# A change to a kernel

A Trainium2 kernel in raw Bass. Each change is traced through the code before it is run; then its result is given, and at the end why.

## The inputs

From the reference program:

~~~python
D_MODEL = 1024
BATCH = 1
SEQ = 1024
DEPTH = 2
N_META = 16
D_MIX = 1024
FOURIER_HEADS = 4
FOURIER_HEAD_DIM = 64
D_FOURIER = FOURIER_HEADS * FOURIER_HEAD_DIM
POOL_WINDOWS = (2, 4, 8, 16)
N_POOL_GROUPS = 4
POOL_GROUP_DIM = 64
D_POOL = N_POOL_GROUPS * POOL_GROUP_DIM
MLA_HEADS = 4
QK_NOPE_DIM = 128
QK_ROPE_DIM = 64
V_HEAD_DIM = 128
D_ATTN = MLA_HEADS * V_HEAD_DIM
Q_LORA_RANK = 384
KV_LORA_RANK = 256
ROPE_THETA = 10000.0
QUERY_BLOCK = 128
NORM_EPS = 1e-6
IN_SIZES = (D_FOURIER, D_FOURIER, D_POOL, D_POOL, Q_LORA_RANK, KV_LORA_RANK, QK_ROPE_DIM, D_ATTN)
D_IN = 2 * D_FOURIER + 2 * D_POOL + Q_LORA_RANK + KV_LORA_RANK + QK_ROPE_DIM + D_ATTN
DEPTH_2 = 1
PLE_DIM = 256
N_BRANCHES = 4
BRANCH_WIDTH = D_MODEL // 4
HEAD_DIM = 64
N_HEADS = BRANCH_WIDTH // HEAD_DIM
S5_GROUP_CH = 16
S5_GROUPS = BRANCH_WIDTH // S5_GROUP_CH
S5_STATE = 64
RWKV_DECAY_LORA = 64
RWKV_AAA_LORA = 64
RWKV_GATE_LORA = 128
D_FF = 4 * D_MODEL
QBLOCK = 128
LN_EPS = 1e-5
def setup_inputs(seed=0):
    out = dict(first_inputs(seed))
    for name, value in second_inputs(seed + 1).items():
        if name != "x":
            out[name + "_2"] = value
    return out
def setup_inputs(seed=0):
    import zlib
    import numpy as np
    out = dict(_drawn_inputs(seed))
    spreads = {}
    factors = {'q_norm_w': 3.501, 'kv_norm_w': 2.747}
    for name, (base, spread) in spreads.items():
        noise = np.random.default_rng([zlib.crc32(name.encode()), seed]).standard_normal(out[name].shape)
        drawn = base * np.exp(spread * noise) if base else spread * noise
        out[name] = __import__('jax').numpy.asarray(drawn.astype(out[name].dtype))
    for name, factor in factors.items():
        out[name] = (out[name] * factor).astype(out[name].dtype)
    return out
~~~

## The kernel

This version passes the check below. Parts that the changes do not touch are left out, as marked.

~~~python
from contextlib import ExitStack, contextmanager
from functools import partial
import math
import numpy as np
import concourse.bass as bass
from concourse import mybir
F32 = mybir.dt.float32
I32 = mybir.dt.int32
FR = mybir.dt.float32r
ACT = mybir.ActivationFunctionType
ALU = mybir.AluOpType
AX = mybir.AxisListType.X
P = 128
# ... lines 14 to 34 left out
F_IN, P_IN, CKV, CQ, KR, F_GATE, P_GATE, A_GATE = 0, 2, 4, 6, 9, 10, 12, 14
# ... lines 36 to 42 left out
        self.psum = ctx.enter_context(nc.psum_tensor("psum", [P, 8, 512], F32))
# ... lines 44 to 101 left out
        rows, m, cols = key
# ... lines 103 to 107 left out
        self.rows, self.last = rows, last
# ... lines 109 to 113 left out
        self.core, self.tiles, self.taken = core, tiles, 0
# ... lines 115 to 143 left out
    def product(self, g, k, acc, hi, lo, nch, ch, kt=KT):
        nc = self.core.nc
        for part, (w, x) in enumerate(((self.hi, hi), (self.hi, lo), (self.lo, hi))):
# ... lines 147 to 150 left out
def gemm(core, n, hi, lo, nch, ch, evac, src, rows, total, sq, coming, ahead, taken, heads):
# ... lines 152 to 155 left out
    with core.phase("x_hi", "x_lo", "squared", "totalled", "next_in") as \
            (block, x_hi, x_lo, squared, totalled, next_in):
        part = FirstTile(core, g0, acc[g0 % 2], hi, lo, nch, ch, src, x_hi, x_lo)
# ... lines 159 to 165 left out
        def _(sp):
            for dst, source in coming:
                sp.dma_start(dst, source).then_inc(next_in, 16)
# ... lines 169 to 212 left out
class FirstTile:
    def __init__(self, core, g, acc, hi, lo, nch, ch, src, x_hi, x_lo):
        self.core, self.g, self.acc, self.hi, self.lo, self.nch, self.ch = core, g, acc, hi, lo, nch, ch
        self.src, self.x_hi, self.x_lo = src, x_hi, x_lo
        self.done = 0
# ... lines 218 to 232 left out
    def scalar(self, act, pieces):
        for n in pieces:
            k, cols = self.pieces[n]
            self.core.nc.scalar.activation(self.hi(k)[:, cols], self.src(k)[:, cols], ACT.Copy).then_inc(self.x_hi, 1)
# ... lines 237 to 242 left out
class ScaledProducts:
    AHEAD = 4
    def __init__(self, core, n, hi, lo, src, scale, nch, ch, r, r_cols, rows, sq, follows):
        self.core, self.n, self.hi, self.lo, self.src, self.scale = core, n, hi, lo, src, scale
        self.nch, self.ch, self.r, self.r_cols = nch, ch, r, r_cols
        self.rows, self.sq = rows, sq
# ... lines 249 to 252 left out
    def begin(self, semaphores):
        (self.x_hi, self.x_lo, self.h_squared, self.h_totalled, self.sums_done, self.var_ready,
         self.r_ready) = semaphores
        self.g0 = self.core.weights.take(self.n)
        self.acc = [self.core.psum[:, 3 * b:3 * b + self.nch, 0:self.ch] for b in range(2)]
    def sync(self, sp, up_to=None, first=0):
# ... lines 259 to 287 left out
    def scalar_start(self, act, ready):
        for k in range(KT):
            ready(act, k)
            self.core.nc.scalar.activation(self.hi(k), self.src(k), ACT.Copy, scale=self.scale(k)).then_inc(self.x_hi, 1)
# ... lines 292 to 300 left out
        self.core.nc.vector.scalar_tensor_tensor(out=self.lo(k), in0=self.src(k), scalar=self.scale(k),
                                                 in1=self.hi(k).bitcast(F32), op0=ALU.mult, op1=ALU.subtract) \
# ... lines 303 to 338 left out
    def vector_tile(self, dve, m, dst, scale=1.0):
# ... lines 340 to 351 left out
def input_products(core, io, slots, more, hi, lo, h, vecs, r, tmp, ones, coming, comes_first, follows):
# ... lines 353 to 358 left out
    with core.phase(*x.SEMAPHORES, "squared", "totalled", "csums_done", "cvar_ready", "cr_ready", "c_normed",
                    "next_in", "row_step", "counts_in0", "counts_in1") as (block, *sems):
        squared, totalled, csums_done, cvar_ready, cr_ready, c_normed, next_in, row_step = sems[len(x.SEMAPHORES):-2]
        rows = InputRows(core, core.nc.vector, slots, more, row_step, sems[-2:])
        ready = comes_first(x, *sems[:len(x.SEMAPHORES)])
        @block.sync
        def _(sp):
            if x.g0:
                sp.wait_ge(core.weights.tile_done, x.g0)
            for dst, source in coming:
                sp.dma_start(dst, source).then_inc(next_in, 16)
# ... lines 370 to 483 left out
class PairedProducts:
# ... lines 485 to 492 left out
        self.core, self.io, self.hi, self.lo, self.w = core, io, hi, lo, core.weights
# ... lines 494 to 501 left out
        self.slots, self.before, last = [], [], {}
# ... lines 503 to 507 left out
    def begin(self, rows, scale, r, wait_plain, semaphores):
        self.rows, self.scale, self.r, self.wait_plain = rows, scale, r, wait_plain
        (pw_in0, pw_in1, self.w_sums, self.w_hi_done, self.w_lo_done, self.scaled, self.t_sums, self.t_hi_done,
         self.t_lo_done, self.done, self.copied, self.step, *self.stored) = semaphores
# ... lines 512 to 535 left out
    def quarter_free(self, eng, p, i):
        u = 4 * p + i
        if u >= 6:
            eng.wait_ge(self.stored[u % 6], 16 * (u // 6))
# ... lines 540 to 545 left out
    def store(self, sp, p, i, step):
# ... lines 547 to 549 left out
        sp.dma_start(self.io["proj2"][m][:, cols], self.quarter(p, i)).then_inc(self.stored[(4 * p + i) % 6], 16)
    def all_stored(self, eng):
        uses = 4 * self.n
        for n in range(6):
            eng.wait_ge(self.stored[n], 16 * ((uses - n + 5) // 6))
# ... lines 555 to 565 left out
    def scalar_weight(self, act, x):
# ... lines 567 to 571 left out
        if self.before[x] is not None:
            act.wait_ge(self.done, self.before[x] + 1)
        self.core.nc.scalar.activation(self.ring(self.w.hi, x), self.source(x), ACT.Copy).then_inc(self.w_hi_done, 1)
    def scalar_copy(self, act, p):
        act.wait_ge(self.done, 7 * p + 1)
# ... lines 577 to 586 left out
    def tensor_pair(self, pe, p):
        nc = self.core.nc
        for j in range(7):
# ... lines 590 to 597 left out
            dst = self.core.psum[:, self.bank(p, j), :]
# ... lines 599 to 608 left out
            last.then_inc(self.done, 1)
# ... lines 610 to 644 left out
    def vector_add(self, dve, p, j, dst, src):
        dve.wait_ge(self.done, 7 * p + j + 1)
# ... lines 647 to 652 left out
        self.core.nc.vector.scalar_tensor_tensor(out=self.quarter(p, i), in0=self.quarter(p, i), scalar=scale, in1=self.r[:, cols],
                                                 op0=ALU.mult, op1=ALU.mult).then_inc(self.step, 1)
    def vector_first(self, dve, p):
        before = self.STEPS * p
# ... lines 657 to 666 left out
        before = self.STEPS * p
# ... lines 668 to 679 left out
def branch_products(core, io, hi, lo, stage, sq, h_all, vecs, r, ones, pairs, s5, coming, comes_first):
# ... lines 681 to 687 left out
    with core.phase(*x.SEMAPHORES, "stored0", "stored1", "h_normed", "h_stored", "next_in", *PairedProducts.SEMAPHORES,
# ... lines 689 to 694 left out
        stored = [stored0, stored1]
# ... lines 696 to 700 left out
        def _(sp):
            sp.wait_ge(w.tile_done, g0)
            for dst, source in coming:
                sp.dma_start(dst, source).then_inc(next_in, 16)
# ... lines 705 to 729 left out
        def _(pool):
# ... lines 731 to 734 left out
            pool.wait_ge(pairs.done, max(n for n in range(7 * pairs.n)
# ... lines 736 to 744 left out
        def _(act):
            def store(m):
                x.wait_read_out(act, m)
                act.dma_start(io["proj2"][PLAIN2[m]], stage[:, m % 2, :]).then_inc(stored[m % 2], 16)
# ... lines 749 to 766 left out
            for b in range(2):
                act.wait_ge(stored[b], 16 * ((plain + 1 - b) // 2))
# ... lines 769 to 774 left out
            act.wait_ge(pairs.done, 7 * (pairs.n - 1) + pairs.S3 + 1)
# ... lines 776 to 778 left out
        def _(dve):
            def tile(m):
                if m >= 2:
                    dve.wait_ge(stored[m % 2], 16 * (m // 2))
# ... lines 783 to 838 left out
class BranchesEnded:
    def __init__(self, pairs, stored_rows, h_stored):
        self.pairs, self.stored_rows, self.h_stored = pairs, stored_rows, h_stored
    def stored(self, eng):
        for b in range(2):
            eng.wait_ge(self.stored_rows[b], 16 * ((len(PLAIN2) + 1 - b) // 2))
        self.pairs.all_stored(eng)
    def h_kept(self, eng):
        eng.wait_ge(self.h_stored, 16 * KT)
    def multiplied(self, eng):
        eng.wait_ge(self.pairs.done, 7 * self.pairs.n)
    def read_out(self, eng):
        eng.wait_ge(self.pairs.step, self.pairs.STEPS * self.pairs.n)
class GateTiles:
    def __init__(self, core, io, hi, lo, r, stage):
        self.core, self.io, self.hi, self.lo, self.r, self.stage = core, io, hi, lo, r, stage
# ... lines 855 to 858 left out
        self.stored = [core.sem("gate_stored0"), core.sem("gate_stored1")]
# ... lines 860 to 883 left out
    def vector(self, dve):
# ... lines 885 to 891 left out
        if x >= 2:
            dve.wait_ge(self.stored[c], 16 * t)
# ... lines 894 to 897 left out
    def sync(self, sp, tiles):
        w = self.core.weights
        for t in range(self.half_stored // 2, self.half_stored // 2 + tiles):
# ... lines 901 to 903 left out
            sp.dma_start(self.io["gates_kept"][t, :, 0:CH2], self.stage[:, 0, :]).then_inc(self.stored[0], 16)
            sp.wait_ge(w.acc_free[g % 2], g // 2 + 1)
            sp.dma_start(self.io["gates_kept"][t, :, CH2:], self.stage[:, 1, :]).then_inc(self.stored[1], 16)
# ... lines 907 to 911 left out
def load_rows(core, io, h, ident, ones, vecs, x, *semaphores):
    w = core.weights
    x.begin(semaphores)
# ... lines 915 to 936 left out
def output_product(core, h, mix, heads, hi, lo, sq, r, coming, x, *semaphores):
# ... lines 938 to 940 left out
    return gemm(core, KT, hi, lo, NC1, CH1, residual, lambda k: mix[:, k, :], lambda m: h[:, m, :], r,
                lambda b: sq[:, b, :], [coming], x.vector_ahead, lambda: x.begin(semaphores), heads=heads)
# ... lines 943 to 982 left out
def fourier_and_pool(core, io, layer, slots, mix, rope, vecs, tensors):
# ... lines 984 to 993 left out
    with core.phase("z_done", "z_saved", *[f"tab{t}" for t in range(NQ)], "time_done", "even_saved", "spectrum_ready",
# ... lines 995 to 1042 left out
        def _(act):
            for t in range(NQ):
                act.wait_ge(z_done, t + 1)
                nc.scalar.activation(z[:, t].rearrange("p j a n -> p (j a n)"), core.psum[0:QT, t % 2, :],
                                     ACT.Copy).then_inc(z_saved, 1)
# ... lines 1048 to 1051 left out
            for j in range(2):
                act.wait_ge(time_done, j + 1)
                even = evens[:, j, :]
                for half in range(2):
                    nc.scalar.activation(even[:, half * HA:half * HA + widths[half]],
                                         core.psum[:, 4 * j + half, 0:widths[half]],
                                         ACT.Copy).then_inc(even_saved, 1)
# ... lines 1059 to 1093 left out
class InputRows:
    PAD = 8
    def __init__(self, core, dve, slots, more, row_step, counts_in):
        self.core, self.dve, self.slots, self.row_step, self.counts_in = core, dve, slots, row_step, counts_in
# ... lines 1098 to 1102 left out
        self.done = 0
    def step(self, ins):
        self.done += 1
        ins.then_inc(self.row_step, 1)
        self.dve.wait_ge(self.row_step, self.done)
# ... lines 1108 to 1131 left out
        for rows, win in ((slice(0, 64), b), (slice(64, P), a)):
# ... lines 1133 to 1156 left out
def latent_heads(core, io, layer, slots, mix, rope, wqk, ident, tensors, first_tile):
# ... lines 1158 to 1181 left out
    with core.phase("pads_set", "wqk_in2", "wqk_in3", "job_done", "job_hi", "job_saved", "qr_step",
# ... lines 1183 to 1194 left out
        def _(pe):
# ... lines 1196 to 1216 left out
            def work(job):
# ... lines 1218 to 1236 left out
                else:
                    k0, src, kt = (3, CKV, 2) if kind == "kn" else (0, CQ, 3)
# ... lines 1239 to 1264 left out
        def _(act):
            for s in steps:
# ... lines 1267 to 1273 left out
                for job in head_jobs(s):
# ... lines 1275 to 1278 left out
                    if kind == "qr":
                        act.wait_ge(qr_ready, ropes[j] + 1)
                        nc.scalar.activation(qr_both[0:64, slot_of(n, c), :], qa[:], ACT.Copy).then_inc(job_hi, 1)
                    if kind == "qn":
                        nc.scalar.activation(qn_hi[:, slot_of(n, c), :], bank(j), ACT.Copy).then_inc(job_hi, 1)
                    if kind == "kn":
                        nc.scalar.activation(kn_hi[n % 2][:, chunk(c)], bank(j), ACT.Copy).then_inc(job_hi, 1)
                    if kind == "v":
                        nc.scalar.activation(v_hi[:, v_tiles(c), :], v_bank(j, c), ACT.Copy).then_inc(job_hi, 1)
# ... lines 1288 to 1298 left out
                if 1 <= s <= tiles:
# ... lines 1300 to 1303 left out
                    nc.scalar.activation(pT_hi[:, :, x % 3 * HT:(x % 3 + 1) * HT].rearrange("p (b t) n -> p b t n", b=3),
                                         turned, ACT.Copy).then_inc(turned_hi, 1)
# ... lines 1306 to 1406 left out
        rows = slice(64 * (g % 2), 64 * (g % 2) + 64)
# ... lines 1408 to 1431 left out
SC = 8
NCH = T2 // SC
S5_G = 16
S5_CH = 16
SHIFTS = 7
KSPAD = NCH // 2
def chain(eng, sem):
    done = [0]
    def link(ins):
        done[0] += 1
        ins.then_inc(sem, 1)
        eng.wait_ge(sem, done[0])
# ... lines 1444 to 1446 left out
def second_block(core, io, h_all, h_life, ones, ident, final_w, r, comes_first):
    nc = core.nc
    with core.scope():
        vecs = core.sb("vecs2", [P, int(V_END)])
        right = ExitStack()
        with core.scope():
# ... lines 1453 to 1457 left out
            with core.scope():
                stage, last_sq = core.sb("stage", [P, 2, T2]), core.sb("last_square", [P, TP])
                ended = branch_products(core, io, hi, lo, stage, last_sq[:], h_all, final_w, r, ones, pairs, s5,
                                        [(vecs[:], io["vec2"])], comes_first)
            h_life.close()
            ybr = right.enter_context(nc.sbuf_tensor("branches", [P, KT, T2], F32, side="right"))
            masks_life = ExitStack()
            masks = masks_life.enter_context(nc.sbuf_tensor("masks", [P, N_MASKS, P], F32, side="right"))
# ... lines 1466 to 1475 left out
class GatedBranches:
    def __init__(self, core, io, gates, ybr, y_hi, y_lo, ring, tmp, rows, hi, lo, x_lo):
        self.core, self.io, self.gates, self.ybr, self.y_hi, self.y_lo = core, io, gates, ybr, y_hi, y_lo
        self.ring, self.tmp, self.rows, self.hi, self.lo, self.x_lo = ring, tmp, rows, hi, lo, x_lo
# ... lines 1480 to 1491 left out
    def make(self):
        core, nc, w, io = self.core, self.core.nc, self.core.weights, self.io
        ybr, y_hi, y_lo, ring, tmp, rows = self.ybr, self.y_hi, self.y_lo, self.ring, self.tmp, self.rows
        with core.phase("gate_in0", "gate_in1", "gate_in2", "gate_in3", "y_hi", "y_lo", "values_done", "opened",
# ... lines 1496 to 1500 left out
            def _(sp):
                for m in range(N_GATES):
                    for b in range(2):
                        sp.wait_ge(self.gates.stored[b], 16 * (m + 1))
# ... lines 1505 to 1531 left out
            def _(act):
                def split(k):
                    nc.scalar.activation(y_hi[:, k, :], ybr[:, k, :], ACT.Copy).then_inc(y_hi_done, 1)
                def high(j, n=3, cols=slice(0, T2)):
                    act.wait_ge(added, 3 * j + n)
                    nc.scalar.activation(self.hi(j)[:, cols], rows(j)[:, cols], ACT.Copy).then_inc(merged_hi, 1)
# ... lines 1538 to 1550 left out
            def _(dve):
# ... lines 1552 to 1559 left out
                for b in range(2):
                    dve.wait_ge(self.gates.stored[b], 16 * N_GATES)
# ... lines 1562 to 1597 left out
def attention_branches(core, io, gates, masks, vecs, ybr):
# ... lines 1599 to 1650 left out
    with core.phase("at_f_in", "at_qk_s0", "at_qk_s1", "at_qk_f0", "at_qk_f1", "at_v_s", "at_v_f", "at_s5_in",
# ... lines 1652 to 1776 left out
        def _(act):
            step = chain(act, abs_step)
            nc.scalar.preload_act_table_set("natural_log_exp_and_others")
            def save_values(kind, hd):
# ... lines 1781 to 1783 left out
                nc.scalar.activation(v[:, kind, hd % 2, :], core.psum[:, 4, :], ACT.Copy).then_inc(v_saved, 1)
# ... lines 1785 to 1789 left out
            for i in range(count + 2):
# ... lines 1791 to 1811 left out
                if i >= 2:
# ... lines 1813 to 1815 left out
                    nc.scalar.activation(probT[:].rearrange("p t n -> p (t n)")[:, 0:width(i - 2)],
                                         core.psum[:, 4:6, :].rearrange("p a n -> p (a n)")[:, 0:width(i - 2)],
                                         ACT.Copy).then_inc(probT_saved, 1)
# ... lines 1819 to 1872 left out
def rwkv_branch(core, io, gates, masks, vecs, ybr):
# ... lines 1874 to 1881 left out
    KKN, BETA, LD, LREL = 0, 2, 4, 6
    A_, G_, BONUS = 0, 2, 4
# ... lines 1884 to 1891 left out
    with core.phase("zeroed", "rw_diff", "rw_mix", "rw_act", "rw_prod", "rw_saved", "lora_in", "rw_kk", "rw_sq",
# ... lines 1893 to 1960 left out
        def _(act):
# ... lines 1962 to 1968 left out
            for n in range(6):
# ... lines 1970 to 1972 left out
                if kind == 0:
                    ins = nc.scalar.activation(halves(rt(LD + j)), acc, ACT.Sigmoid, bias=vecs[:, V_W0 + j:V_W0 + j + 1])
                elif kind == 1:
                    ins = nc.scalar.activation(halves(ext[:, A_ + j, :]), acc, ACT.Sigmoid,
                                               bias=vecs[:, V_A0 + j:V_A0 + j + 1])
                else:
                    ins = nc.scalar.activation(halves(ext[:, G_ + j, :]), acc, ACT.Copy)
                ins.then_inc(saved, 1)
                if kind == 0:
                    act.wait_ge(saved, n + 1)
                    nc.scalar.activation(rt(LD + j), rt(LD + j), ACT.Copy, scale=DECAY_SCALE).then_inc(decay_ready, 1)
# ... lines 1984 to 2134 left out
def rwkv_chunks(core, gates, masks, raw, xs, mids, state, ybr, rows_kept):
    nc = core.nc
    psum = core.psum
# ... lines 2138 to 2174 left out
    with core.phase("c_zeroed", "c_diff", "c_exp", "c_scaled", "c_padded", "c_T", "c_Tsaved", "c_gram", "c_gsaved",
# ... lines 2176 to 2181 left out
        def _(act):
# ... lines 2183 to 2195 left out
            for c in range(-1, count + 1):
                for n in range(1, LEVELS):
                    if 0 <= c < count:
                        for g in range(2):
                            act.wait_ge(y_done, 12 * c + 2 * n + g - 1)
                            nc.scalar.activation(XY[:, 2 * g:2 * g + 2, :].rearrange("p h n -> p (h n)"),
                                                 psum[:, g, 0:256], ACT.Copy).then_inc(y_saved, 1)
                    if c >= 1 and n == 1:
                        act.wait_ge(rhs_done, c)
                        nc.scalar.activation(rhs[:, 0, :], psum[:, 4, 0:256], ACT.Copy).then_inc(rhs_saved, 1)
# ... lines 2206 to 2218 left out
                    if c + 1 < count and n == 3:
                        act.wait_ge(T_done, 2 * c + 3)
                        nc.scalar.activation(tm[:, (c + 1) % 2, 0:2].rearrange("p a j n -> p (a j n)"), psum[:, 6, :],
                                             ACT.Copy).then_inc(T_saved, 1)
                    if c + 1 < count and n == 4:
                        act.wait_ge(T_done, 2 * c + 4)
                        nc.scalar.activation(tm[:, (c + 1) % 2, 2].rearrange("p j n -> p (j n)"), psum[:, 7, 0:256],
                                             ACT.Copy).then_inc(T_saved, 1)
        @block.vector
        def _(dve):
            link = chain(dve, dve_step)
            def scale(h, i):
                now, old = half(h), half(h, 4)
                ins = None
                if i == 0:
                    dve.wait_ge(exp_done, 3 * h + 1)
                    ins = nc.vector.tensor_tensor(raw[:, 2:4, old], raw[:, 2:4, old], ybr[:, 4:6, now], ALU.mult)
                if i == 1:
                    ins = nc.vector.tensor_tensor(xs[:, 2:4, now], xs[:, 2:4, now], ybr[:, 4:6, now], ALU.mult)
                if i == 2:
                    dve.wait_ge(exp_done, 3 * h + 2)
                    ins = nc.vector.tensor_tensor(raw[:, 0:2, old], raw[:, 0:2, old], raw[:, 4:6, old], ALU.mult)
                if i == 3:
                    dve.wait_ge(exp_done, 3 * h + 3)
                    ins = nc.vector.tensor_tensor(xs[:, 0:2, now], xs[:, 0:2, now], raw[:, 6:8, old], ALU.mult)
                ins.then_inc(scaled_ready, 1)
# ... lines 2245 to 2291 left out
        def _(pool):
            def pad(c):
# ... lines 2294 to 2297 left out
                for i, src in ((0, b(c)), (1, k(c))):
                    dst = padded[:, i].rearrange("p (j e) n -> p j e n", e=2)
                    nc.gpsimd.tensor_copy(dst[0:64, :, 0, :], src[0:64]).then_inc(padded_ready, 1)
                    pool.wait_ge(padded_ready, 4 * c + 2 * i + 1)
                    nc.gpsimd.tensor_copy(dst[64:P, :, 1, :], src[64:P]).then_inc(padded_ready, 1)
# ... lines 2303 to 2316 left out
        def _(pe):
# ... lines 2318 to 2355 left out
            def end(c, step):
# ... lines 2357 to 2380 left out
                if step == 2:
                    pe.wait_ge(u_saved, c + 1)
                    pe.wait_ge(gram_saved, 5 * c + 5)
                    for j in range(2):
                        nc.tensor.matmul(psum[:, 4, j * P:(j + 1) * P], state[:, j, :], r(c)[:, j, :],
                                         start=True, stop=False)
                        for e in range(2):
                            hd = 2 * j + e
                            dst = psum[64 * e:64 * e + 64, 4, j * P:(j + 1) * P]
                            nc.tensor.matmul(dst, rhs[:, 1, hd * 64:(hd + 1) * 64], RBT[:, hd, :],
                                             start=False, stop=False)
                            last = nc.tensor.matmul(dst, time_major[:, 2, j, e * 64:(e + 1) * 64], RKT[:, hd, :],
# ... lines 2393 to 2440 left out
class S5Inputs:
    FIN_AT, SMALL_AT, LATE_AT, SHORT_AT = 44032, 52224, 57344, 192512
    def __init__(self, core, ident):
        self.core, self.ident = core, ident
        self.at = self.FIN_AT
        self.fin = self.home("s5_in", [P, 2, 8, P])
        assert self.at == self.SMALL_AT
        self.pw = self.home("s5_powers", [P, 2, SC + 1, 8])
        self.aw = self.home("s5_shift_powers", [P, 3, 7, 8])
        self.bb = self.home("s5_bbar", [P, 3, 8, S5_CH])
        self.at = self.SHORT_AT
        self.par = self.home("s5_par", [P, 3, 8])
        self.bc = self.home("s5_bc", [P, 4, 8, S5_CH])
        self.tmp = self.home("s5_tmp", [P, 16, 8])
        self.rnd = self.home("s5_round", [P, 8], I32)
        self.products = self.home("s5_products", [P, 2, 4 * 8])
        self.at = self.LATE_AT
        self.u = self.home("s5_u", [P, 2, T2])
        self.ug = self.home("s5_ug", [P, S5_G, NCH])
        self.kt = self.home("s5_scan_tmp", [P, 2, 2, T2])
        self.hout = self.home("s5_out", [P, 2, S5_G, (SC + 1) * S5_CH])
        self.glu = self.home("s5_glu", [P, 2, 2, P])
        self.scratch = core.place("s5_in_products", [P, 2, CH2], 188416)
    def home(self, name, shape, dt=F32):
        at = self.at
# ... lines 2466 to 2475 stand in the diff
    def load_rows(self, act, io):
        for m in range(2):
            act.dma_start(self.u[:, m, :], io["proj2"][P_S5 + m]).then_inc(self.u_in, 16)
            for i in range(SC):
                act.dma_start(self.ug[S5_CH * i:S5_CH * (i + 1), 8 * m:8 * m + 8, :],
                             io["proj2"][P_S5 + m].rearrange("(g c) (i n) -> i c g n", g=8, i=SC)[i]) \
                    .then_inc(self.u_in, 16)
    def wait_rows(self, eng):
        eng.wait_ge(self.u_in, 16 * 2 * (SC + 1))
    def scalar_clear(self, act):
        for e in range(2):
            rows = slice(64 * e, 64 * e + 64)
            for part in range(2):
                out = self.hout[rows, part].rearrange("p (t e) n -> p t e n", e=2)[:, :, 1 - e, :]
                self.core.nc.scalar.activation(out, self.ident[rows, 0:1].unsqueeze(2).broadcast_to(out.shape), ACT.Copy,
                                               scale=0.0).then_inc(self.out_cleared, 1)
    def scalar_step(self, act):
        act.wait_ge(self.par_in, 16)
        self.core.nc.scalar.activation(self.tmp[:, 0, :], self.par[:, 2, :], ACT.Exp).then_inc(self.exp_ready, 1)
    def scalar_angle(self, act):
# ... lines 2496 to 2502 left out
        self.link = link = chain(dve, self.stepped)
        def tt(o, a, b_, op):
            link(nc.vector.tensor_tensor(o, a, b_, op))
# ... lines 2506 to 2508 left out
        self.tt, self.ts = tt, ts
    def cmul(self, out_re, out_im, ar, ai, br, bi, p, q):
        tt = self.tt
# ... lines 2512 to 2519 left out
        nc, tt, ts, link, rnd = self.core.nc, self.tt, self.ts, self.link, self.rnd
# ... lines 2521 to 2529 left out
        for part in (6.28125, 0.0019350051879882812, 3.0199159819999247e-07):
# ... lines 2531 to 2534 left out
    def vector_coefficients(self, dve, part):
        nc, tt, ts, link, pw, bb, bc = self.core.nc, self.tt, self.ts, self.link, self.pw, self.bb, self.bc
        lre, lim = self.par[:, 0, :], self.par[:, 1, :]
        (_, mag, _, _, sn, sh, den, nr, fre, fim, t1, t2, _, rdn, _, _) = (self.tmp[:, i, :] for i in range(16))
        lbr, lbi = pw[:, 0, 1, :], pw[:, 1, 1, :]
# ... lines 2540 to 2560 left out
        def wide(ap):
            return ap.unsqueeze(2).broadcast_to([P, 8, S5_CH])
        if part == 2:
            dve.wait_ge(self.bc_in, 16)
            tt(bb[:, 0], wide(fre), bc[:, 0], ALU.mult)
            tt(bb[:, 2], wide(fim), bc[:, 1], ALU.mult)
            tt(bb[:, 0], bb[:, 0], bb[:, 2], ALU.subtract)
            tt(bb[:, 1], wide(fre), bc[:, 1], ALU.mult)
            tt(bb[:, 2], wide(fim), bc[:, 0], ALU.mult)
            tt(bb[:, 1], bb[:, 1], bb[:, 2], ALU.add)
    def vector_powers(self, dve, n):
        nc, link, pw = self.core.nc, self.link, self.pw
        if n == 1:
            link(nc.vector.memset(pw[:, 0, 0, :], 1.0))
            link(nc.vector.memset(pw[:, 1, 0, :], 0.0))
        some, last = slice(1, n + 1), [pw[:, q, n, :].unsqueeze(1).broadcast_to([P, n, 8]) for q in range(2)]
        s1, s2 = (self.products[:, q, 0:n * 8].rearrange("p (n t) -> p n t", t=8) for q in range(2))
        p = self.cmul(None, pw[:, 1, n + 1:2 * n + 1, :], pw[:, 0, some, :], pw[:, 1, some, :], last[0], last[1],
                      s1, s2)
        link(nc.vector.tensor_copy(pw[:, 0, n + 1:2 * n + 1, :], p))
    def vector_shift_powers(self, dve, which):
        nc, link, pw, aw = self.core.nc, self.link, self.pw, self.aw
        t1, t2 = self.tmp[:, 10, :], self.tmp[:, 11, :]
        if which[0] == 1:
            link(nc.vector.tensor_copy(aw[:, 0:2, 0, :], pw[:, :, SC, :]))
        for n in which:
            p = self.cmul(None, aw[:, 1, n, :], aw[:, 0, n - 1, :], aw[:, 1, n - 1, :], aw[:, 0, n - 1, :],
                          aw[:, 1, n - 1, :], t1, t2)
            link(nc.vector.tensor_copy(aw[:, 0, n, :], p))
        if which[-1] == 6:
# ... lines 2591 to 2599 stand in the diff
            return pw[:, q, n0:n1, :].rearrange("p n t -> p t n").unsqueeze(3).broadcast_to([P, 8, w, S5_CH])
        def coeff(i):
            return bc[:, i].unsqueeze(2).broadcast_to([P, 8, w, S5_CH])
        a, c2 = (kt[:, 0, q, 0:8 * w * S5_CH].rearrange("p (t x) -> p t x", t=8) for q in range(2))
        a4, c4 = (ap.rearrange("p t (n c) -> p t n c", n=w) for ap in (a, c2))
        tt(a4, powers(part), coeff(2), ALU.mult)
        tt(c4, powers(1 - part), coeff(3), ALU.mult)
# ... lines 2607 to 2621 stand in the diff
            t = slice(4 * half, 4 * half + 4)
            pr, pi = (pw[:, q, SC - 1::-1, t].rearrange("p i t -> p t i").unsqueeze(3).broadcast_to([P, 4, SC, S5_CH])
                      for q in range(2))
            br, bi = (bb[:, q, t].unsqueeze(2).broadcast_to([P, 4, SC, S5_CH]) for q in range(2))
            s1, s2, out = (ap.rearrange("p (t i c) -> p t i c", t=4, i=SC) for ap in (
                self.scratch[:, 0, :], self.scratch[:, 1, :], flat(fin[:, part, t])))
            tt(s1, pr, bi if part else br, ALU.mult)
            tt(s2, pi, br if part else bi, ALU.mult)
            tt(out, s1, s2, ALU.add if part else ALU.subtract)
def s5_branch(core, io, gates, masks, vecs, ybr, inputs, ended, ident, coming):
    nc = core.nc
    x = inputs
    u, kt, fin = x.u, x.kt, x.fin
    toe = core.sb("s5_toeplitz", [P, S5_G, P])
    glu = x.glu
    assert nc.sbuf_base <= x.FIN_AT
    finT = ybr[:, BR_S5:BR_S5 + 2, :].rearrange("p a (t n) -> p a t n", t=8)
    ks = [ybr[:, 2 + 3 * n:5 + 3 * n, :].rearrange("p a t -> p (a t)")
          .rearrange("p (q t n) -> p q t n", q=2, t=8) for n in range(2)]
    gates.two = True
    (g_saved, l_saved, dve_step, toe_in, rest_in) = s5_states(core, io, gates, ident, x, finT, toe, ks, ended,
                                                               [(glu[:], io["s5_glu_w"])] + coming)
    ug, hout = x.ug, x.hout
    final = ks[SHIFTS % 2]
    yg = fin.rearrange("p a t n -> p (a t) n")
    y = kt[:, 0]
    z = kt[:, 1]
    def by_chunk(row):
        return row.rearrange("p (i c) -> p c i", i=SC)
    with core.phase("yg_done", "yg_saved", "y_out0", "y_out1", "y_in0", "y_in1", "ys_saved", "gelu_ready", "glu_done", "glu_ready",
# ... lines 2652 to 2655 left out
        def _(sp):
# ... lines 2657 to 2659 left out
            for j in range(2):
                sp.wait_ge(y_out[j], 16)
                for g in range(8):
                    sp.dma_start(y[S5_CH * g:S5_CH * (g + 1), j, :].rearrange("c (i n) -> c i n", i=SC),
                                 io["s5_outputs"][j].rearrange("(i c) g n -> g c i n", i=SC)[g]).then_inc(y_in[j], 16)
# ... lines 2665 to 2674 left out
        def _(pe):
            pe.wait_ge(g_saved, 4)
            pe.wait_ge(l_saved, 4)
            pe.wait_ge(toe_in, 16 * SC)
            pe.wait_ge(dve_step, 2 * 16 * SHIFTS)
            for q in range(4):
                for g in range(4 * q, 4 * q + 4):
                    dst = core.psum[:, q, (g % 4) * P:(g % 4 + 1) * P]
                    nc.tensor.matmul(dst, toe[:, g, :], ug[:, g, :], start=True, stop=False)
                    for part in range(2):
                        last = nc.tensor.matmul(dst, hout[:, part, g, S5_CH:], final[:, part, g // 2, KSPAD - 1:KSPAD - 1 + NCH],
# ... lines 2686 to 2698 left out
        def _(act):
            for q in range(4):
                act.wait_ge(yg_done, q + 1)
                nc.scalar.activation(yg[:, 4 * q:4 * q + 4, :].rearrange("p g n -> p (g n)"), core.psum[:, q, :],
                                     ACT.Copy).then_inc(yg_saved, 1)
# ... lines 2704 to 2711 left out
        def _(dve):
# ... lines 2713 to 2718 left out
                gates.vector(dve)
            for m in range(2):
                dve.wait_ge(glu_ready, m + 1)
                nc.vector.tensor_tensor(ybr[:, BR_S5 + m, :].rearrange("p (c i) -> p c i", i=SC), by_chunk(z[:, m, :]),
                                        by_chunk(y[:, m, :]), ALU.mult).then_inc(s5_done, 1)
            for _half in range(3):
                gates.vector(dve)
def s5_states(core, io, gates, ident, x, finT, toe, ks, ended, coming):
    nc = core.nc
    fin, ug, bb, hout, kt, aw = x.fin, x.ug, x.bb, x.hout, x.kt, x.aw
    toe_row = kt.rearrange("p a b n -> p (a b n)")[0:S5_CH, 0:S5_G * P].rearrange("p (g n) -> p g n", g=S5_G)
    with core.phase("f_T", "f_Tsaved", "g_done", "g_saved", "toe_in", "l_done", "l_saved", "k_dve", "rest_in",
                    "cleared", "toe_cleared") as \
            (block, fT, fT_saved, g_done, g_saved, toe_in, l_done, l_saved, dve_step, rest_in, cleared, toe_cleared):
        def g_bank(q):
            return (4, 5, 0, 1)[q]
        @block.sync
        def _(sp):
            ended.stored(sp)
            ended.h_kept(sp)
            gates.sync(sp, 1)
            sp.wait_ge(x.out_made, 1)
            for dst, source in coming:
                sp.dma_start(dst, source).then_inc(rest_in, 16)
            sp.wait_ge(toe_cleared, 1)
            sp.wait_ge(g_saved, 4)
            for i in range(SC):
                sp.dma_start(toe[S5_CH * i:S5_CH * (i + 1), :, S5_CH * i:P],
                             toe_row[:, :, 0:P - S5_CH * i]).then_inc(toe_in, 16)
            gates.sync(sp, 9)
# ... lines 2749 to 2754 stand in the diff
            gates.tensor(pe, 2 * KT)
            ended.read_out(pe)
            for q in range(4):
                if q >= 2:
                    pe.wait_ge(fT_saved, q - 1)
                for n in range(4):
                    last = nc.tensor.transpose(core.psum[:, 2 + q % 2, n * P:(n + 1) * P],
                                               fin[:, q // 2, 4 * (q % 2) + n, :], ident[:])
                last.then_inc(fT, 1)
            x.wait_rows(pe)
            for part in range(2):
                pe.wait_ge(fT_saved, 2 * part + 2)
                for t in range(8):
                    for e in range(2):
                        last = nc.tensor.matmul(
                            core.psum[64 * e:64 * e + 64, 2 * part + t // 4, (t % 4) * P:(t % 4 + 1) * P],
                            finT[:, part, t, 64 * e:64 * e + 64], ug[:, 2 * t + e, :], start=True, stop=True)
# ... lines 2772 to 2777 stand in the diff
                for g in range(4 * q, 4 * q + 4):
                    dst = core.psum[0:S5_CH, g_bank(q), (g % 4) * P:(g % 4 + 1) * P]
                    nc.tensor.matmul(dst, bb[:, 0, g // 2, :], hout[:, 0, g, 0:P], start=True, stop=False)
                    last = nc.tensor.matmul(dst, bb[:, 1, g // 2, :], hout[:, 1, g, 0:P], start=False, stop=True)
                last.then_inc(g_done, 1)
# ... lines 2783 to 2798 stand in the diff
                    nc.scalar.activation(ks[0][:, part, :, KSPAD:].rearrange("p (a t) n -> p a t n", a=2)[:, a],
                                         core.psum[:, 2 * part + a, :].rearrange("p (t n) -> p t n", t=4), ACT.Copy) \
                        .then_inc(l_saved, 1)
            nc.scalar.activation(toe[:], ident[:, 0:1].unsqueeze(2).broadcast_to(toe.shape), ACT.Copy, scale=0.0) \
                .then_inc(toe_cleared, 1)
            for q in range(4):
                act.wait_ge(g_done, q + 1)
                nc.scalar.activation(toe_row[:, 4 * q:4 * q + 4, :].rearrange("p g n -> p (g n)"),
                                     core.psum[0:S5_CH, g_bank(q), :], ACT.Copy).then_inc(g_saved, 1)
        @block.vector
        def _(dve):
            done = [0]
            def shifted(dst, part, x, factor, add, t):
                if done[0] >= 16:
                    dve.wait_ge(dve_step, done[0] - 15)
                nc.vector.scalar_tensor_tensor(out=dst[:, part, t, KSPAD:], in0=x, scalar=factor[:, t:t + 1], in1=add,
                                               op0=ALU.mult, op1=ALU.add).then_inc(dve_step, 1)
                done[0] += 1
                if done[0] > 20 and done[0] % 12 == 8:
                    gates.vector(dve)
            x.vector_outs(dve)
            ended.stored(dve)
# ... lines 2821 to 2824 left out
            for n in range(SHIFTS):
                src, dst, d = ks[n % 2], ks[1 - n % 2], 1 << n
                back = slice(KSPAD - d, KSPAD + NCH - d)
                for part in range(2):
                    for t in range(8):
                        shifted(dst, part, src[:, 0, t, back], aw[:, part, n], src[:, part, t, KSPAD:], t)
                for part in range(2):
                    for t in range(8):
                        shifted(dst, part, src[:, 1, t, back], aw[:, 2 - 2 * part, n], dst[:, part, t, KSPAD:], t)
# ... lines 2834 to 2883 left out
def output_halves(core, io, block, branches, h_tiles, h_in, hi, lo, merged_lo, kept, norms, mlp):
# ... lines 2885 to 2887 left out
    with core.phase("other_done", "other_free", "swept", "swept_free") as (block, other_done, other_free, swept, swept_free):
# ... lines 2889 to 3003 left out
        def _(dve):
            def residual(half, m, out, done):
                norm = norms[half]
                if m < 2:
                    nc.vector.scalar_tensor_tensor(out=norm.x(m), in0=norm.x(m), scalar=float(ALPHA), in1=out,
                                                   op0=ALU.mult, op1=ALU.add).then_inc(done, 1)
                else:
                    nc.vector.tensor_tensor(norm.x(m), norm.x(m), out, ALU.add).then_inc(done, 1)
# ... lines 3012 to 3087 left out
class HalfNorm:
# ... lines 3089 to 3092 left out
    def __init__(self, core, half, tiles, rows, small, bank, g, b, out, ones, ident, semaphores):
        self.core, self.half, self.tiles, self.sm, self.bank = core, half, tiles, small, bank
        self.heads, self.rows, self.squares = rows
        self.g, self.b, self.out, self.ones, self.ident = g, b, out, ones, ident
        (self.early, self.c_summed, self.c_ready, self.shifted, self.late_shifted, self.squared, self.late, self.sq_added,
         self.summed, self.small, self.root, self.diag, self.spread, self.scaled, self.subtracted, self.ready, *rest) = semaphores
# ... lines 3099 to 3118 left out
    def shift_pair(self, dve, k, bank, done):
        dve.wait_ge(self.c_summed, 1)
        self.core.nc.vector.scalar_tensor_tensor(
            out=self.x(k, 2), in0=self.core.psum[:, bank:bank + 1, :].broadcast_to([P, 2, CH2]), scalar=-1.0 / (KT // 2 * P),
            in1=self.x(k, 2), op0=ALU.mult, op1=ALU.add).then_inc(done, 1)
# ... lines 3124 to 3180 left out
    def subtract(self, dve, k, scaled, n=2):
# ... lines 3182 to 3185 left out
    def copy_shift(self, act):
        act.wait_ge(self.spread, 2)
        self.core.nc.scalar.activation(self.row(self.SHIFT), self.psum(1), ACT.Copy).then_inc(self.copied, 1)
# ... lines 3189 to 3194 left out
        self.core.nc.scalar.activation(self.x(k), self.x(k), ACT.Identity, bias=self.b(k), scale=self.g(k)) \
            .then_inc(self.ready, 1)
    def store(self, sp, order):
        for n, k in enumerate(order):
            sp.wait_ge(self.ready, n + 1)
            cols = slice(self.half * CH2, (self.half + 1) * CH2)
            sp.dma_start(self.out[:, k, cols], self.tiles[:, k, cols]).then_inc(self.stored, 16)
class BlockMlp:
# ... lines 3203 to 3211 left out
    def __init__(self, core, io, x, x_hi, x_lo, hidden, total, r, values, firsts, norms, semaphores):
        self.core, self.io, self.x, self.x_hi, self.x_lo, self.hidden = core, io, x, x_hi, x_lo, hidden
        self.total, self.firsts, self.norms = total, firsts, norms
        self.pT, self.w_values = values
        (in0, in1, in2, self.w_summed, self.w_high, self.w_low, self.chunk_done, self.x_summed, self.x_high, self.x_low,
         self.kept, self.added, self.relued, self.hidden_21, self.hidden_done, self.tail_added, self.gate_open,
         self.values_in, self.values_done, self.gated) = semaphores
# ... lines 3219 to 3236 left out
        self.ended = {double[4]: e for e, double in enumerate(self.doubles) if double[4] is not None}
        act_ops = {0: (2, 1, 1, 0, 0, 0, 0), 1: (0,) * 7}
        dve_ops = {0: (0, 1, 1, 2, 1, 2, 1), 1: (2, 2, 2, 2, 1, 2, 1)}
        self.act_ops, self.dve_ops, self.banks, self.before, latest = [0], [0], [], [], {4: None, 0: None, 2: None}
# ... lines 3241 to 3332 left out
        return self.slot(self.core.weights.sums, j) if self.where(j)[2] in self.SUMS else self.raw[j % 3][:, 0:4]
# ... lines 3334 to 3361 left out
    def wait_term(self, eng, n, u, block):
# ... lines 3363 to 3365 left out
        if i >= 7:
            done = 2 * ((i - 7) % 2) + u + 1
            if block == (1, 0):
                eng.wait_ge(self.hidden_21, 4 * half + done)
            else:
                eng.wait_ge(self.hidden_done, 12 * half + {(0, 0): 0, (0, 1): 4, (1, 1): 8}[block] + done)
# ... lines 3372 to 3383 left out
    def part_sum(self, dve, n, u):
        q = self.product_of(n)
        if self.SIGNS[q]:
            for block in self.TERMS[q]:
                self.wait_term(dve, n, u, block)
            done = self.pieces(n) - 2 + u
            if done:
                dve.wait_ge(self.x_low, done)
# ... lines 3392 to 3427 left out
        w, psum = self.core.weights, self.core.psum
# ... lines 3429 to 3464 left out
        self.core.nc.scalar.activation(self.first_part(e, below, c), self.bank_pair(e), ACT.Copy, scale=scale) \
# ... lines 3466 to 3469 left out
        part = self.first_part(e, below, c)
# ... lines 3471 to 3473 left out
        part = self.total_part(e, below, c)
# ... lines 3475 to 3491 left out
    def make(self, block):
        nc, core, w = self.core.nc, self.core, self.core.weights
        before, after = self.firsts
# ... lines 3495 to 3499 left out
        def _(sp):
# ... lines 3501 to 3509 left out
            sp.wait_ge(zero.stored, 16 * KT)
            sp.wait_ge(one.stored, 16 * KT)
# ... lines 3512 to 3931 left out
        core = Core(nc, ctx)
# ... lines 3933 to 3942 left out
        core.weights = Weights(core, tiles)
# ... lines 3944 to 3968 left out
~~~

## The check

Each version is built for the chip and then run in the instruction-level simulator with its race detector on. The run must end, and the outputs must be finite and agree with the reference within bounds. A version can fail by a data race, a semaphore race, a deadlock, NaN or inf, wrong values, a read of memory that it has not written, or a refusal by the build. The simulator fills memory that was never written with NaN and refuses most reads of bytes that still belong to an earlier tile.

## Change 1, to the kernel above

~~~diff
--- before.py
+++ after.py
@@ -2466,10 +2466,10 @@
         self.at += -(-4 * math.prod(shape[1:]) // 64) * 64
         return self.core.place(name, shape, at, dt)
     SEMAPHORES = ("s5_dve", "s5_exp", "s5_ang", "s5_sin", "s5_par_in", "s5_bc_in", "s5_u_in",
-                  "s5_out_made", "s5_out_cleared")
+                  "s5_out_made", "s5_out_cleared", "s5_pool")
     def begin(self, semaphores):
         (self.stepped, self.exp_ready, self.ang_ready, self.sin_ready, self.par_in, self.bc_in,
-         self.u_in, self.out_made, self.out_cleared) = semaphores
+         self.u_in, self.out_made, self.out_cleared, self.pool_step) = semaphores
     def sync_parameters(self, sp, io):
         sp.dma_start(self.par[:], io["s5_par"]).then_inc(self.par_in, 16)
         sp.dma_start(self.bc[:], io["s5_bc"]).then_inc(self.bc_in, 16)
@@ -2591,9 +2591,32 @@
             link(nc.vector.tensor_scalar(aw[:, 2], aw[:, 1], -1.0, None, ALU.mult))
     def vector_outs(self, dve):
         for n0, n1 in ((0, SC), (SC, SC + 1)):
-            for part in range(2):
-                self.vector_out(dve, n0, n1, part)
-    def vector_out(self, dve, n0, n1, part):
+            self.vector_out(dve, n0, n1)
+    def gpsimd_outs(self, pool):
+        nc, pw, bc, hout = self.core.nc, self.pw, self.bc, self.hout
+        done = 0
+        for n0, n1 in ((0, SC), (SC, SC + 1)):
+            w = n1 - n0
+            a, c2 = (self.kt[:, 1, q, 0:8 * w * S5_CH].rearrange("p (t n c) -> p t n c", t=8, n=w) for q in range(2))
+            for q, out in ((1, a), (0, c2)):
+                power = pw[:, q, n0:n1, :].rearrange("p n t -> p t n").unsqueeze(3).broadcast_to([P, 8, w, S5_CH])
+                coeff = bc[:, 2 + (1 - q)].unsqueeze(2).broadcast_to([P, 8, w, S5_CH])
+                if done:
+                    pool.wait_ge(self.pool_step, done)
+                nc.gpsimd.tensor_tensor(out, power, coeff, ALU.mult).then_inc(self.pool_step, 1)
+                done += 1
+            pool.wait_ge(self.pool_step, done)
+            nc.gpsimd.tensor_tensor(a, a, c2, ALU.add).then_inc(self.pool_step, 1)
+            done += 1
+            pool.wait_ge(self.pool_step, done)
+            for e in range(2):
+                rows = slice(64 * e, 64 * e + 64)
+                dst = hout[rows, 1].rearrange("p (t e) n -> p t e n", e=2)[:, :, e, n0 * S5_CH:n1 * S5_CH]
+                nc.gpsimd.tensor_scalar(dst.rearrange("p t (n c) -> p t n c", n=w), a[rows], -1.0, None, ALU.mult) \
+                    .then_inc(self.pool_step, 1)
+                done += 1
+        self.pool_steps = done
+    def vector_out(self, dve, n0, n1, part=0):
         nc, tt, link, pw, bc, kt, hout = self.core.nc, self.tt, self.link, self.pw, self.bc, self.kt, self.hout
         w = n1 - n0
         def powers(q):
@@ -2607,15 +2630,11 @@
         for e in range(2):
             rows = slice(64 * e, 64 * e + 64)
             dst = hout[rows, part].rearrange("p (t e) n -> p t e n", e=2)[:, :, e, n0 * S5_CH:n1 * S5_CH]
-            if part == 0:
-                tt(dst, a[rows], c2[rows], ALU.subtract)
+            ins = nc.vector.tensor_tensor(dst, a[rows], c2[rows], ALU.subtract)
+            if n0 and e:
+                ins.then_inc(self.out_made, 1)
             else:
-                ins = nc.vector.scalar_tensor_tensor(out=dst, in0=a[rows], scalar=-1.0, in1=c2[rows],
-                                                     op0=ALU.mult, op1=ALU.subtract)
-                if n0 and e:
-                    ins.then_inc(self.out_made, 1)
-                else:
-                    link(ins)
+                link(ins)
     def vector_in(self, dve, part):
         tt, pw, bb, fin = self.tt, self.pw, self.bb, self.fin
         for half in range(2):
@@ -2749,6 +2768,7 @@
         @block.gpsimd
         def _(pool):
             ended.multiplied(pool)
+            x.gpsimd_outs(pool)
             gates.gpsimd(pool, 10)
         @block.tensor
         def _(pe):
@@ -2772,6 +2792,7 @@
                 last.then_inc(l_done, 1)
             pe.wait_ge(x.out_made, 1)
             pe.wait_ge(x.out_cleared, 4)
+            pe.wait_ge(x.pool_step, x.pool_steps)
             for q in range(4):
                 if q == 2:
                     pe.wait_ge(l_saved, 2)
@@ -2783,16 +2804,16 @@
             gates.tensor(pe, 18 * KT)
         @block.scalar
         def _(act):
-            ended.stored(act)
             ended.h_kept(act)
+            for q in range(4):
+                act.wait_ge(fT, q + 1)
+                nc.scalar.activation(finT[:, q // 2, 4 * (q % 2):4 * (q % 2) + 4, :].rearrange("p t n -> p (t n)"),
+                                     core.psum[:, 2 + q % 2, :], ACT.Copy).then_inc(fT_saved, 1)
             for n in range(2):
                 pads = ks[n][:, :, :, 0:KSPAD].rearrange("p q t n -> p (q t) n")
                 nc.scalar.activation(pads, ident[:, 0:1].unsqueeze(2).broadcast_to(pads.shape), ACT.Copy, scale=0.0) \
                     .then_inc(cleared, 1)
-            for q in range(4):
-                act.wait_ge(fT, q + 1)
-                nc.scalar.activation(finT[:, q // 2, 4 * (q % 2):4 * (q % 2) + 4, :].rearrange("p t n -> p (t n)"),
-                                     core.psum[:, 2 + q % 2, :], ACT.Copy).then_inc(fT_saved, 1)
+            ended.stored(act)
             for part in range(2):
                 act.wait_ge(l_done, part + 1)
                 for a in range(2):
~~~

### Trace

1. Hunks in order.
 - `SEMAPHORES`/`begin`: a tenth semaphore, `s5_pool`, bound to `pool_step`.
 - `vector_outs`: DVE now does part 0 only. The new `gpsimd_outs` does part 1 on Pool, through `kt[:, 1]`, into `hout[:, 1]`, reading `pw` and `bc`.
 - `vector_out`: the `scalar_tensor_tensor` arm goes, and `out_made` now rides on the part 0 write.
 - Pool block in `s5_states`: `x.gpsimd_outs(pool)` before `gates.gpsimd(pool, 10)`.
 - PE: a wait on `pool_step` before the `g_done` products.
 - ACT: the `finT` copies move ahead of the pads, and `ended.stored(act)` moves behind both.

2. Semaphore names: the tuple gains one name at its end and `begin` unpacks ten in the same order. The phase that creates them and the slice handed to `begin` are among the left-out lines. `input_products` slices by `len(x.SEMAPHORES)` for its own object. No printed line fixes the count nine.

3. Arithmetic of part 1. The old code had `a = powers(1)*coeff(2)`, `c2 = powers(0)*coeff(3)`, out = -a - c2. In the new loop q=1 gives `pw[:, 1]` with `bc[:, 2 + 0]` into `a`, and q=0 gives `pw[:, 0]` with `bc[:, 3]` into `c2`. The add followed by the multiply by -1.0 gives -(a + c2), the same value. Part 0 keeps `a - c2` with `powers(0)*coeff(2)` and `powers(1)*coeff(3)`.

4. Shapes. For n0=0, w=8, and 8*8*16 = 1024 elements, which fits the T2 row of `kt[:, 1, q]` given NCH = T2/8 = 128. For n0=8, w=1, and 128 elements. The destination `hout[rows, 1]` viewed as (t e) selects [64, 8, 128] at columns 0:128, then [64, 8, 16] at 128:144; split as (n c) it matches `a[rows]`. Operands are a partition dim plus three free dims, the form DVE already used. All are fp32 in SBUF. The Trainium skill's PSUM page forbids GpSimd only PSUM operands, and none appear here.

5. Pool's own ordering. First trip: op 1 has no wait and raises the count to 1; op 2 waits 1, making 2; the add waits 2, making 3; a wait for 3; the two negations make 4 and 5. Second trip: the multiply into `a` waits 5, so both readers of `a` have finished before it is overwritten; then 6, 7, 8, and the negations give 9 and 10. The two negations write disjoint partitions. The skill's GPSIMD page warns that consecutive Pool instructions do not order the cores; every true dependency here has a completion wait anyway. `self.pool_steps = 10`.

6. Is `pool_steps` set before PE uses it? The `@block.gpsimd` body is printed ahead of `@block.tensor`, and the passing code shares Python state across block bodies in written order. PE then waits for 10, which exactly ten increments reach.

7. `out_made`: with part 0 only, n0=8 and e=1 occurs once, after the other three writes were linked and waited for. PE and SP both wait for 1. PE's wait thus covers part 0 and its `pool_step` wait covers part 1. Cleared cells `[:, :, 1 - e, :]` are disjoint from Pool's `[:, :, e, ...]` and remain covered by `out_cleared >= 4`.

8. Scratch collision? DVE works in `kt[:, 0, q]`, Pool in `kt[:, 1, q]`. `toe_row` is the first 2048 of 4096 elements on partitions 0-15, which is `kt[:, 0]`; ACT writes it after `g_done`, hence after `out_made`. `z = kt[:, 1]` is used in the following phase behind PE products that come after PE's `pool_step` wait. There is no overlap.

9. Earlier owners of `kt[:, 1]`. From `LATE_AT` 57344: `u` 8192, `ug` 8192, so `kt` spans 73728-90111 and its second half 81920-90111; `hout` follows. DVE wrote `kt[:, 0]` and `hout` without `ended.stored`, and Pool first waits for all pair products through `ended.multiplied(pool)`. The printed lines do not place the former tile, but bytes on both sides were already being written early in this phase, and Pool waits for every PE product.

10. Who orders Pool's reads of `pw` and `bc`? DVE writes `pw` in `vector_powers`, and the `bc` load is waited for by DVE at `dve.wait_ge(self.bc_in, 16)`. Pool has no wait on `stepped` or `bc_in`. In the printed Pool block its edge is `pairs.done >= 7*n`, raised by PE. PE's last products wait for DVE's `step` count, so a chain DVE to PE to Pool exists for whatever DVE did before the last count they wait for. `pw` is needed early: `vector_shift_powers` and `vector_in` both read it and follow it, and `fin` must be complete before `ended.read_out(pe)` lets PE transpose it. Where the powers sit among DVE's pair work is in lines 783-838, left out. A placement too late in DVE's pair work could leave a race; this stays the main doubt.

11. ACT reorder. The removed early wait protected against stores from `stage` and the quarter ring. `finT` and the pads of `ks` lie in `ybr`, which opens after `h_life.close()`, and `ended.h_kept(act)` still precedes both. `toe`, on the left side where the stores' sources were, is written after `ended.stored(act)`. PE's transposes still wait for `ended.read_out(pe)`, so banks 2 and 3 are read out before reuse. Pads are written with cleared counts 1 and 2 as before; they and `finT` occupy separate `ybr` rows if BR_S5 lies outside rows 2-7, as the original order also needed.

12. Deadlock? Pool's new work waits only on PE products of the previous phase and on itself. PE's later `gates.tensor(pe, 18 * KT)` may wait for Pool's gate work, which is delayed but not blocked. ACT's `finT` copies need `fT`, which needs no pads; `fT_saved` now comes earlier. DVE's `ended.stored` is untouched. No cycle closes.

13. Weighing: values, shapes, counts and Pool's self-ordering hold. The riskiest new access is Pool's read of `pw` and `bc`, ordered through `ended.multiplied(pool)` and the DVE work behind those products; a data race would be the failure if the powers come too late on DVE. The powers head a chain that must finish before the last pair is read out, so the forecast is that the version passes.

Verdict before the run: it passes the check (chance of passing: 66 in 100).

### Result

The version failed with a data race.

~~~text
RaceCondition: Single-core race (core 0)
WRITE(masks) without proper synchronization with prior op READ(s5_bc_107) which is Pool instruction #185, but this WRITE is only synchronized with Pool instructions through #184. The current op is SDMA packets on HWDGE queue of SP (qSPDynamicHW) engines 0,1,2,3,4,5,6,7,8,9,10,11,12,13,14,15 (#168 on engine 0).
Prior Instruction I-12821 :  PL TensorTensor wait:S[pair_done_9]>=63 out=[dt.float32@s5_scan_tmp_119_set+2048:[[4096, 128], [1, 1024]]] in=[dt.float32@s5_powers_99_set+72:[[144, 128], [1, 8], [8, 8], [0, 16]], dt.float32@s5_bc_107_set+256:[[512, 128], [16, 8], [0, 8], [1, 16]]] op=AluOpType.mult  update:S[s5_pool_9]++1
Current Instruction I-12753 :  SP DMACopy out=[dt.float32@masks_set:[[1920, 128], [1, 1920]]] in=[dt.float32@in_masks_set:[[1920, 128], [1, 1920]]] queue=qSPDynamicHW mode=Copy oob_is_err=True cce_op=AluOpType.bypass single_packet=False ant_dge_precooked=True  update:S[rest_in_12]+=16
~~~

## Trying a fix

The prior op is Pool #185, I-12821: the first multiply of `gpsimd_outs`, reading `s5_bc_107` from element 256, `bc[:, 2]`. The current op, SP's I-12753, loads `masks`, whose bytes overlap `bc`, and is ordered only after Pool #184. SP guards `coming` with `sp.wait_ge(x.out_made, 1)`. Before the change, `out_made` followed both parts' reads on DVE; now it rides on DVE's part 0 write, while Pool reads `bc[:, 2]` and `bc[:, 3]` in both trips. Step 7 checked only `hout` behind it. SP must also wait for Pool's five steps per trip, two trips: 10. Waiting at SP leaves DVE and Pool independent. The `@block.sync` body stands before `@block.gpsimd`, where `pool_steps` is set, so the count is written out. PE already waits for both.

~~~diff
--- before.py
+++ after.py
@@ -2758,4 +2758,5 @@
             gates.sync(sp, 1)
             sp.wait_ge(x.out_made, 1)
+            sp.wait_ge(x.pool_step, 10)
             for dst, source in coming:
                 sp.dma_start(dst, source).then_inc(rest_in, 16)
~~~

Count 10 is reached only after all of Pool's multiplies have read `bc`, so the `masks` load follows them. Pool's ten steps wait for pair products and for themselves, never for SP, so no cycle closes. The count matches PE's wait and no further increments exist. The remaining risk is a second race hidden behind this one, in Pool's later writes to `kt[:, 1]` or `hout[:, 1]`, or in the moved ACT copies; a pass is likelier. Chance of passing: 82 in 100.

The patched version failed with a data race.

~~~text
RaceCondition: Serialization hazard (Pool instruction with Q7 core 0 reading SBUF partitions 64-79 then Pool instruction with Q7 core 4 reading SBUF partitions 64-79): the earlier instruction is Pool instruction #195 and engine Pool is only synchronized with Pool instructions through #193 when the current instruction issues; two Q7 cores both reading, or both writing, the same 16 SBUF partitions at the same time can corrupt data and hang the Pool engine (seen on trn2 hardware). Make the Pool engine wait for the earlier instruction's completion before it issues the current one.
Earlier instruction:
[cut]
~~~

### A second try, on top of the first

The `masks` race is no longer reported; another fault that it hid now shows. Pool #195 has core 0 on partitions 64-79, so its operand starts at partition 64: the negation of `a[64:128]` in `gpsimd_outs`. The later one has core 4 there, so it starts at partition 0. Within the trips a multiply after the negations waits for 5; after the second trip no wait follows. Pool's last wait is for 8, before negations 9 and 10, which fits synchronization stopping at #193, two short of #195. The later instruction is likely the first of `gates.gpsimd(pool, 10)`; its text is cut. Step 5 called Pool's own order complete. Pool must wait for 10 before leaving `gpsimd_outs`; the two negations work on disjoint partitions and need nothing between them.

~~~diff
--- before.py
+++ after.py
@@ -2616,4 +2616,5 @@
                     .then_inc(self.pool_step, 1)
                 done += 1
+        pool.wait_ge(self.pool_step, done)
         self.pool_steps = done
     def vector_out(self, dve, n0, n1, part=0):
~~~

The new wait asks for 10, which Pool's own earlier increments reach, so it cannot block on another engine. Both last negations are then complete before the gate work issues, and the different mapping of cores to partitions no longer meets an instruction in flight. Counts stay at 10 for PE and SP. A further race could still be hidden in the left-out users of these bytes or in the moved ACT copies, but passing is the likelier outcome. Chance of passing: 80 in 100.

The patched version passed the check.

Both reports are gone and the check passes; the patched version was not run on a chip. The two waits cure the faults and keep the split between DVE and Pool. Waiting for 10 holds SP past the last `bc` read, Pool's own step 7, so three steps more than that load needs. The gap of two fits steps 8 and 10, but the numbers alone do not name the negation: with step 1 at #185, one Pool instruction per step puts step 10 at #194. The passing wait does name it, for it adds the completion of steps 9 and 10 alone, and of these only step 10 starts at partition 64. That the later instruction belongs to `gates.gpsimd` remains a guess at left-out lines.

## Why change 1 failed

The rule, from code and message, is that a load over reused bytes must wait for every engine's last read. Before the change, DVE made both parts and linked every read of `bc` ahead of `out_made`, so that one count was enough for SP. A chip can be harmed: the Trainium skill describes engines as independent and synchronised only through semaphores, so late Pool reads could take mask data as coefficients. No run here shows how often.

The second fault has a rule of its own. Pool counts its Q7 cores from an operand's start partition. `a[rows]` with `e` = 1 starts at 64, so cores 0 to 3 serve partitions 64-127, which cores 4 to 7 serve in an operand starting at 0. Two cores must not both read, or both write, the same 16 SBUF partitions at once. Where the start partition changes that way, Pool needs the earlier instruction's completion. Before the change, DVE made these half outputs. This hazard too is real on trn2.

The trace in hindsight. Step 7 went wrong. It noted "PE and SP both wait for 1", then checked only PE: "PE's wait thus covers part 0 and its `pool_step` wait covers part 1". What SP's wait protects was never asked. The printed `sp.wait_ge(x.out_made, 1)` stands directly before the `coming` loads, so it marks the inputs as free, and outside Pool itself the diff adds a `pool_step` wait on PE alone.

Step 5 went wrong too. It judged Pool's order by "every true dependency", that is by data, and stopped at the last negation. It did not ask which core serves partition 64 in that operand, nor what `gates.gpsimd(pool, 10)` issues next. The printed lines show no Pool wait between the two; the gate code is left out.

Step 10 asked only whether `bc` and `pw` were written before Pool's reads, not who overwrites them afterwards. Its main doubt was not the reported pair, and the patched version adds no wait there. Step 13 repeated that doubt as the riskiest access and held that "Pool's self-ordering" was sound, so its forecast of a pass was wrong on two counts. Step 8 checked later users of `kt` but not of `bc`.

Step 9 leaned on DVE's earlier writes, which prove nothing for Pool. The counts in steps 4 and 5, ten Pool steps included, recount correctly, and step 3's arithmetic stands.

To carry over. When part of a computation moves to another engine, list every wait on the old engine's completion semaphore, and for each one that frees bytes to be written again check that the new engine's reads are ordered before that write too. If that engine is Pool, also wait for an earlier instruction wherever a later one's start partition makes a different core read, or write, the same partitions.
